# A change to a kernel

A Trainium2 kernel in Tile for eight cores. Each change is traced through the code before it is run; then its result is given, and at the end why.

## The inputs

From the reference program:

~~~python
D_MODEL = 1024
BATCH = 1
SEQ = 512
DEPTH = 2
CHUNK = 64
N_EVEN = (DEPTH + 1) // 2
N_ODD = DEPTH // 2
EPS = 1e-6
POOL_WINDOWS = (2, 4, 8, 16)
POOL_GROUP = D_MODEL // 8
POOL_WIDTH = POOL_GROUP * len(POOL_WINDOWS)
SC_WIDTH = D_MODEL // 2
SC_GROUPS = 8
CONV_WIDTH = 3
AB_IN = POOL_WIDTH + 3 * SC_WIDTH
AB_OUT = POOL_WIDTH + SC_WIDTH
GLA_HEADS = 4
GLA_DK = D_MODEL // 2
GLA_DV = D_MODEL
GLA_HK = GLA_DK // GLA_HEADS
GLA_HV = GLA_DV // GLA_HEADS
GLA_RANK = 16
GLA_TAU = 16.0
GLA_IN = 2 * GLA_DK + 2 * GLA_DV + GLA_RANK
D_FF = 2816
kernel_name = "hybrid_pool_shortconv_gla_convffn"
_drawn_inputs = setup_float32
def setup_float32(seed: int = 0) -> dict:
    key = jax.random.key(0)
    ks = jax.random.split(key, 24)
    nrm = jax.random.normal
    f = jnp.float32
    return {
        "x": nrm(ks[0], (BATCH, SEQ, D_MODEL), f),
        "mix_norm": 1.0 + 0.02 * nrm(ks[1], (DEPTH, D_MODEL), f),
        "ffn_norm": 1.0 + 0.02 * nrm(ks[2], (DEPTH, D_MODEL), f),
        "ab_w_in": nrm(ks[3], (N_EVEN, D_MODEL, AB_IN), f) * D_MODEL ** -0.5,
        "pool_w": nrm(ks[4], (N_EVEN, len(POOL_WINDOWS), POOL_GROUP, POOL_GROUP), f) * POOL_GROUP ** -0.5,
        "pool_b": 0.02 * nrm(ks[5], (N_EVEN, POOL_WIDTH), f),
        "pool_scale": 1.0 + 0.02 * nrm(ks[6], (N_EVEN, POOL_WIDTH), f),
        "sc_conv_w": nrm(ks[7], (N_EVEN, CONV_WIDTH, SC_WIDTH), f) * CONV_WIDTH ** -0.5,
        "sc_conv_b": 0.02 * nrm(ks[8], (N_EVEN, SC_WIDTH), f),
        "ab_w_out": nrm(ks[9], (N_EVEN, AB_OUT, D_MODEL), f) * AB_OUT ** -0.5,
        "gla_w_in": nrm(ks[10], (N_ODD, D_MODEL, GLA_IN), f) * D_MODEL ** -0.5,
        "gla_w_g2": nrm(ks[11], (N_ODD, GLA_RANK, GLA_DK), f) * GLA_RANK ** -0.5,
        "gla_b_g": 0.1 * nrm(ks[12], (N_ODD, GLA_DK), f),
        "gla_norm": 1.0 + 0.02 * nrm(ks[13], (N_ODD, GLA_HV), f),
        "gla_w_out": nrm(ks[14], (N_ODD, GLA_DV, D_MODEL), f) * GLA_DV ** -0.5,
        "ffn_w_up": nrm(ks[15], (DEPTH, D_MODEL, 2 * D_FF), f) * D_MODEL ** -0.5,
        "ffn_conv_w": nrm(ks[16], (DEPTH, CONV_WIDTH, D_FF), f) * CONV_WIDTH ** -0.5,
        "ffn_conv_b": 0.02 * nrm(ks[17], (DEPTH, D_FF), f),
        "ffn_w_down": nrm(ks[18], (DEPTH, D_FF, D_MODEL), f) * D_FF ** -0.5,
        "final_norm": 1.0 + 0.02 * nrm(ks[19], (D_MODEL,), f),
    }
def setup_float32(seed=0):
    import zlib
    import numpy as np
    out = dict(_drawn_inputs(seed))
    spreads = {}
    factors = {'ffn_norm': 2.883,
     'pool_b': 3.753,
     'pool_scale': 4.369,
     'sc_conv_b': 4.108,
     'gla_b_g': 3.266,
     'gla_norm': 6.956,
     'ffn_conv_b': 4.32,
     'final_norm': 2.848}
    for name, (base, spread) in spreads.items():
        noise = np.random.default_rng([zlib.crc32(name.encode()), seed]).standard_normal(out[name].shape)
        drawn = base * np.exp(spread * noise) if base else spread * noise
        out[name] = __import__('jax').numpy.asarray(drawn.astype(out[name].dtype))
    for name, factor in factors.items():
        out[name] = (out[name] * factor).astype(out[name].dtype)
    return out
def setup_inputs():
    return {k: jnp.asarray(v).astype(jnp.bfloat16) for k, v in setup_float32(0).items()}
~~~

## The kernel

This version passes the check below. Parts that the changes do not touch are left out, as marked.

~~~python
import numpy as np
import ml_dtypes
from concourse import mybir
import concourse.bass as bass
G = [list(range(8))]
A = mybir.AluOpType
F = mybir.ActivationFunctionType
BF = mybir.dt.bfloat16
FP = mybir.dt.float32
I32 = mybir.dt.int32
ALL8 = ("core_a", "core_b", "hbm")
QUAD = ("core_a", "core_b")
NP = 2
T = 512 // NP
O = T // 8
NJ = T // 128
NH = 2
HID = ((0, 128), (128, 128), (256, 96))
EPS = 1e-6
def input_shard_spec():
    return {
        "pool_w": (None, QUAD, "hbm", None),
        "pool_b": (None, QUAD),
        "pool_scale": (None, QUAD),
        "sc_conv_w": (None, None, ALL8),
        "sc_conv_b": (None, ALL8),
        "gla_w_g2": (None, None, QUAD),
        "gla_b_g": (None, QUAD),
        "gla_norm": (None, "hbm"),
        "gla_w_out": (None, ALL8, None),
        "ffn_conv_w": (None, None, ALL8),
        "ffn_conv_b": (None, ALL8),
        "ffn_w_down": (None, ALL8, None),
    }
def _tables():
    m = np.arange(128)
    ident = np.eye(128, dtype=np.float32)
    mask = ((m[:, None] // 64 == m[None, :] // 64) & (m[:, None] <= m[None, :])).astype(np.float32)
    cst = np.concatenate([ident, mask], axis=1).astype(ml_dtypes.bfloat16)
    band = np.zeros((8, 128, 272), np.float32)
    lag = m[None, :] - m[:, None]
    for c in range(8):
        w = 2 << (c // 2)
        inside = ((lag >= 0) & (lag < w)).astype(np.float32)
        band[c, :, 0:128] = inside / np.minimum(m[None, :] + 1, w) - ident
        band[c, :, 128:256] = inside / w - ident
        band[c, :, 256:272] = ((lag + 128 < w)[:, 0:16]).astype(np.float32) / w
    return cst, band.astype(ml_dtypes.bfloat16)
class Buf:
    def __init__(self, plan, tag, shape, dt, tile=None, spare=0):
        self.plan, self.tag, self.shape, self.dt, self.tile = plan, tag, shape, dt, tile
        self.spare = spare
    @property
    def t(self):
        if self.tile is None:
            self.tile = self.plan.make(self)
        return self.tile
class Plan:
    LAT = 0.2
    SAME = {"V": 0.13, "S": 0.1, "PE": 0.0, "D": 0.0}
    def __init__(self, pools, slots):
        self.pools, self.slots = pools, slots
        self.ops = []
        self.ahead = 0.0
        self.last = {}
    def make(self, b):
        pool, n = self.slots[b.tag]
        return self.pools[pool].tile(b.shape, b.dt, name=b.tag, tag=b.tag, bufs=n)
    def buf(self, tag, shape, dt, spare=0):
        return Buf(self, tag, shape, dt, spare=spare)
    def op(self, eng, cost, r, w, fn, lat=0.0, at=None):
        i = len(self.ops)
        deps = set()
        def entries(key):
            b, sub = key if isinstance(key, tuple) else (key, None)
            subs = self.last.setdefault(b, {})
            for s_, e in subs.items():
                if sub is None or s_ is None or s_ == sub:
                    yield e
        for key in r:
            for e in entries(key):
                deps.update((j, True) for j in e[0])
        for key in w:
            for e in entries(key):
                deps.update((j, True) for j in e[0])
                deps.update((j, False) for j in e[1])
        for key in r:
            b, sub = key if isinstance(key, tuple) else (key, None)
            self.last[b].setdefault(sub, ([], []))[1].append(i)
        for key in w:
            b, sub = key if isinstance(key, tuple) else (key, None)
            if sub is None:
                self.last[b] = {None: ([i], [])}
            else:
                self.last[b][sub] = ([i], [])
        touched = {k[0] if isinstance(k, tuple) else k for k in (*r, *w)}
        self.ops.append(dict(i=i, eng=eng, cost=cost, lat=lat, deps=[d for d in deps if d[0] != i], fn=fn, at=at, ahead=self.ahead,
                             bufs=[b for b in touched if b.tag]))
        return i
    def run(self, after):
# ... lines 101 to 106 left out
        left = {}
# ... lines 108 to 110 left out
        def gap(a, b, raw):
            if ops[a]["eng"] == ops[b]["eng"]:
                return ops[a]["lat"] + (self.SAME[ops[a]["eng"]] if raw else 0.0)
            return ops[a]["lat"] + self.LAT
        way = [0.0] * n
        for i in reversed(range(n)):
# ... lines 117 to 128 left out
        while done < n:
# ... lines 130 to 142 left out
            assert best, ("the plan cannot go on", [(ops[i]["eng"], [b.tag for b in ops[i]["bufs"] if b not in held]) for i in open_], {t: len(v) for t, v in slots.items()})
            first = min(best)[0]
            eng = ops[min(best)[1]]["eng"]
            s, i = min(((s, i) for s, i in best if s <= first + 0.05 and ops[i]["eng"] == eng), key=lambda e: (-way[e[1]] - ops[e[1]]['ahead'], e[1]))
            o = ops[i]
            start[i] = s
            end = s + o["cost"]
            free[o["eng"]] = end
            for b in o["bufs"]:
                if b not in held:
                    slots[b.tag].remove(min(slots[b.tag]))
                    held.add(b)
                until[b] = max(until.get(b, 0.0), end + o["lat"] + self.LAT)
                left[b] -= 1
                if not left[b]:
                    slots[b.tag].append(until[b])
            open_.discard(i)
            done += 1
            for j, raw in succ[i]:
                ready[j] = max(ready[j], end + gap(i, j, raw))
                missing[j] -= 1
                if not missing[j]:
                    open_.add(j)
        self.start = start
        marks = []
        for i in sorted(range(n), key=lambda i: (start[i], i)):
            o = ops[i]
            got = o["fn"]()
            if o["eng"] == "D" and o["at"] is not None and o["at"] > 0:
                old = [m for m in marks if m[0] <= start[i] - 0.8]
                if old:
                    for g in got:
                        after(g, max(old, key=lambda m: m[0])[1])
            elif o["eng"] in ("V", "S", "PE") and got is not None:
                marks.append((start[i] + o["cost"], got))
def kernel(tc, ins, outs):
    nc = tc.nc
    V, S, P, PE, SP = nc.vector, nc.scalar, nc.gpsimd, nc.tensor, nc.sync
    out = outs[0]
    x = ins["x"]
    cst_np, band_np = _tables()
    cst_d = nc.inline_tensor(cst_np, name="cst_tab")
    band_d = nc.inline_tensor(band_np, name="band_tab")
    ET = mybir.EngineType
    with tc.sbuf_pool(name="w", bufs=1) as wp, tc.sbuf_pool(name="act", bufs=2) as ap_, \
            tc.psum_pool(name="ps", bufs=1) as pp, \
            tc.manual_schedule(engines={ET.PE, ET.Activation, ET.DVE, ET.SP}):
        def wt(shape, dt, name):
            return wp.tile(shape, dt, name=name)
        SLOTS = {"ps": ("ps", 8)}
        SPARE = {"uv": 3, "pd": 1, "ms": 0, "kv": 0, "po": 1}
        plan = Plan({"ps": pp, "sb": ap_}, SLOTS)
        def buf(tag, shape, dt=FP, n=2, pool="sb"):
            SLOTS.setdefault(tag, (pool, n * NP // 2 if pool == "sb" else n))
            return plan.buf(tag, shape, dt)
        def keep(shape, dt, name):
            return Buf(plan, None, shape, dt, wt(shape, dt, name))
        TAB = Buf(plan, None, None, None)
        def op(eng, cost, r, w, fn, lat=0.0, at=None, tab=False):
            return plan.op(eng, cost, [*r, TAB] if tab else r, w, fn, lat, at)
        def table(name, at=None):
            op("S", 1.28, [], [TAB], lambda: S.preload_act_table_set(name), at=at)
        def after(i, *deps):
            for d in deps:
                tc.add_manual_dep(i.ins, d.ins.name,
                                  mybir.DependencyInfo(mybir.DependencyClass.Sync, mybir.DependencyReason.DATA),
                                  reason="pace")
        def vt(n):
            return 0.06 + n * 1.09e-3
        def vp(n):
            return 0.13 + n * 1.06e-3
        def vh(n):
            return 0.06 + n * 0.53e-3
        def sa(n, ptr=0):
            return 0.07 + n * 0.83e-3 + 0.09 * ptr
        def mm(n, count):
            return 0.02 + count * n * 0.49e-3
        H = [keep([128, 8, 256], BF, f"xT{h}") for h in range(2)]
        SP.dma_start_transpose(out=H[0].t[:], in_=x[0, 0:256, :])
        def xT(p, *k):
            t = H[p * T // 256].t
            o = p * T % 256
            return t[:, k[0]:k[1], o:o + T] if k else t[:, :, o:o + T]
        def xB(p):
            return H[p * T // 256]
        stM = keep([16, 128], BF, "stM")
        S.dma_start(out=stM.t[:], in_=ins["mix_norm"][:, :].rearrange("l (m p) -> (l m) p", p=128))
        cst = keep([128, 256], BF, "cst")
        S.dma_start(out=cst.t[:], in_=cst_d[:, :])
        S.preload_act_table_set("natural_log_exp_and_others")
        ident, amask = cst.t[:, 0:128], cst.t[:, 128:256]
        sp_pid = SP.partition_id()
        act_pid = S.partition_id()
        dve_pid = V.partition_id()
        quad = sp_pid // 2
        Win = keep([128, 8, 4, 64], BF, "Win")
        win_d = ins["ab_w_in"][0].rearrange("(k p) (s c) -> p k s c", p=128, s=4)
        for sec in (2, 3):
            S.dma_start(out=Win.t[:, :, sec, :], in_=win_d[:, :, sec, bass.ds(act_pid * 64, 64)])
        for sec in (1, 0):
            SP.dma_start(out=Win.t[:, :, sec, :], in_=win_d[:, :, sec, bass.ds(sp_pid * 64, 64)])
        stA = keep([128, 128], BF, "stA")
        V.memset(stA.t[:], 0.0)
        P.dma_start(out=stA.t[0:3, 64:128], in_=ins["sc_conv_w"][0])
        P.dma_start(out=stA.t[3:4, 64:128], in_=ins["sc_conv_b"][:, :])
        P.dma_start(out=stA.t[4:5, :], in_=ins["pool_b"][:, :])
        P.dma_start(out=stA.t[5:6, :], in_=ins["pool_scale"][:, :])
# ... lines 250 to 260 left out
        WoP = keep([128, 1024], BF, "WoP")
        SP.dma_start(out=WoP.t[:], in_=ins["ab_w_out"][0, bass.ds(quad * 128, 128), :])
        pw = keep([64, 128], BF, "pw")
        SP.dma_start(out=pw.t[:], in_=ins["pool_w"][0, 0])
        band = keep([128, 272], BF, "band")
        SP.dma_start(out=band.t[:], in_=band_d[bass.ds(sp_pid, 1), :, :].rearrange("a p f -> (a p) f"))
        SP.dma_start(out=Wo.t[64:128, :], in_=ins["ab_w_out"][0, bass.ds(sp_pid * 64 + 512, 64), :])
        SP.dma_start_transpose(out=H[1].t[:], in_=x[0, 256:512, :])
        def here(key, at):
            op("D0", 0.0, [], [key], lambda: None, at=at)
# ... lines 271 to 295 left out
        def load(cost, key, fn, at=None):
            if at is not None:
                clock[0] = at
            op("D", cost, [], [key], fn, lat=1.8, at=clock[0])
        def load_up(l, at):
            up = ins["ffn_w_up"][l].rearrange("(k p) n -> p k n", p=128)
            for dst, off in ((Wu[l], 0), (Wv[l], 2816)):
                for kk in range(0, 8, 2):
                    load(0.55, (dst, kk), lambda dst=dst, off=off, kk=kk: [
                        SP.dma_start(out=dst.t[:, kk:kk + 2, :], in_=up[:, kk:kk + 2, bass.ds(sp_pid * 352 + off, 352)])], at)
                    at = None
        def load_down(l):
            for j, (o, n) in enumerate(HID):
                load(0.79, (Wd[l], j), lambda j=j, o=o, n=n: [SP.dma_start(out=Wd[l].t[:n, j, :], in_=ins["ffn_w_down"][l, o:o + n, :])])
        def load_gla(at):
            gw = ins["gla_w_in"][0].rearrange("(k p) n -> p k n", p=128)
            def cols(key, dst, off):
                for kk in (0, 4):
                    load(0.73, (key, (off, kk)), lambda kk=kk: [SP.dma_start(out=dst[:, kk:kk + 4, :], in_=gw[:, kk:kk + 4, off])])
            load(0.45, Wl, lambda: [SP.dma_start(out=Wl.t[:], in_=gw[:, :, 3072:3088])], at)
            load(0.02, Wg2, lambda: [SP.dma_start(out=Wg2.t[:], in_=ins["gla_w_g2"][0])])
            cols(Wr, Wr.t, bass.ds(sp_pid * 128 + 2048, 128))
            cols(Wgv, Wgv.t[:, :, 0:128], bass.ds(sp_pid * 128 + 1024, 128))
            cols(Wgv, Wgv.t[:, :, 128:256], bass.ds((quad * 4 + 1 - sp_pid) * 128 + 1024, 128))
            cols(Wq, Wq.t, bass.ds(quad * 128, 128))
            cols(Wk, Wk.t, bass.ds(quad * 128 + 512, 128))
            load(0.76, Wgo, lambda: [SP.dma_start(out=Wgo.t[:], in_=ins["gla_w_out"][0])])
        load_up(0, 10.0)
        load_down(0)
# ... lines 325 to 327 left out
        def const(shape, dt, name, *fills):
            b = keep(shape, dt, name)
            for sl, v in fills:
                V.memset(b.t[sl], v)
            return b
# ... lines 333 to 348 left out
        def ps(kind, shape, dt=FP):
            return plan.buf("ps", shape, dt, SPARE[kind])
        def load_mixg():
            t = ps("ms", [128, 16], BF)
            op("PE", 0.1, [stM, cst], [t], lambda: PE.transpose(t.t[:], stM.t[:], ident[0:16, 0:16]))
            op("V", 0.08, [t], [(vM, 0)], lambda: V.tensor_copy(out=vM.t[:, 0:8], in_=t.t[:, 0:8]))
            op("V", 0.08, [t], [(vM, 1)], lambda: V.tensor_scalar(out=vM.t[:, 8:16], in0=t.t[:, 8:16], scalar1=0.375, scalar2=None, op0=A.mult))
        dgc = keep([128, 3, 64], BF, "dgc")
        def load_vA():
            t = ps("ms", [128, 128], BF)
            op("PE", 0.1, [stA, cst], [t], lambda: PE.transpose(t.t[:], stA.t[:], ident))
            op("V", 0.08, [t], [vA], lambda: V.tensor_copy(out=vA.t[:], in_=t.t[:, 0:8]))
            for k in range(3):
                op("V", 0.1, [vA], [(dgc, k)], lambda k=k: V.tensor_scalar(
                    out=dgc.t[64:128, k, :], in0=ident[64:128, 64:128], scalar1=vA.t[64:128, k:k + 1], scalar2=None, op0=A.mult))
        dgf = keep([128, 2, 3, 3, 128], BF, "dgf")
        def load_vB():
# ... lines 366 to 370 left out
            def turn():
                for j, (o, n) in enumerate(HID):
                    i = PE.transpose(c.t[:n, j, :], stC.t[:, o:o + n], ident[0:8, 0:8])
                return i
# ... lines 375 to 377 left out
            for l in range(2):
                for j, (o, n) in enumerate(HID):
                    for k in range(3):
                        op("V", 0.16, [(vC, j), cst], [(dgf, (l, j))], lambda l=l, j=j, k=k, n=n: V.tensor_scalar(
                            out=dgf.t[:n, l, j, k, :n], in0=ident[:n, :n], scalar1=vC.t[:n, j, 3 * l + k:3 * l + k + 1], scalar2=None, op0=A.mult))
        xres = [keep([128, 8, O], FP, f"xres{p}") for p in range(NP)]
        pbias = keep([128, 8], FP, "pbias")
        def fold_pool():
            psw = ps("ms", [128, 64], BF)
            op("PE", 0.1, [pw, cst], [psw], lambda: PE.transpose(psw.t[:], pw.t[:], ident[0:64, 0:64]))
            pwT = keep([128, 64], BF, "pwT")
            op("V", 0.16, [psw, vA], [pwT], lambda: V.tensor_scalar(out=pwT.t[:], in0=psw.t[:], scalar1=vA.t[:, 5:6], scalar2=None, op0=A.mult))
            pbs = keep([128, 1], BF, "pbs")
            op("V", 0.13, [vA], [pbs], lambda: V.tensor_scalar(out=pbs.t[:], in0=vA.t[:, 4:5], scalar1=vA.t[:, 5:6], scalar2=0.5, op0=A.mult, op1=A.mult))
            for hh in range(2):
                pc = ps("pd", [64, 512])
                cs = slice(hh * 512, (hh + 1) * 512)
                op("PE", 0.3, [pwT, WoP], [pc], lambda pc=pc, cs=cs: PE.matmul(pc.t[:], lhsT=pwT.t[:], rhs=WoP.t[:, cs], start=True, stop=True))
                if hh:
                    op("S", 0.48, [pc], [(Wo, (0, hh))], lambda pc=pc, cs=cs: S.activation(out=Wo.t[0:64, cs], in_=pc.t[:], func=F.Copy))
                else:
                    op("V", 0.6, [pc], [(Wo, (0, hh))], lambda pc=pc, cs=cs: V.tensor_copy(out=Wo.t[0:64, cs], in_=pc.t[:]))
            psb = ps("ms", [128, 8])
            def bias():
                for m in range(8):
                    i = PE.matmul(psb.t[:, m:m + 1], lhsT=WoP.t[:, m * 128:(m + 1) * 128], rhs=pbs.t[:], start=True, stop=True)
                return i
            op("PE", 0.2, [WoP, pbs], [psb], bias)
            op("V", 0.08, [psb], [pbias], lambda: V.tensor_copy(out=pbias.t[:], in_=psb.t[:]))
        def add_bias():
            ball = keep([128, 8, 8], FP, "ball")
            bsum = keep([128, 8], FP, "bsum")
            op("D", 0.2, [pbias], [ball], lambda: send(ball.t[:], pbias.t[:], "b", repeat="R p m -> S p R m"), lat=0.9)
            op("V", 0.14, [ball], [bsum], lambda: V.tensor_reduce(
                out=bsum.t[:], in_=ball.t[:].rearrange("p r m -> p m r"), op=A.add, axis=mybir.AxisListType.X))
            for p in range(NP):
                op("V", vt(8 * O), [xres[p], bsum], [xres[p]], lambda p=p: V.tensor_tensor(
                    out=xres[p].t[:], in0=xres[p].t[:], in1=bsum.t[:].unsqueeze(2).to_broadcast([128, 8, O]), op=A.add))
        sent = []
        def in_turn():
            t = next(i for i in reversed(nc.cur_bb.bb.instructions) if "HostgenTrigger" in type(i).__name__)
            if sent:
                tc.add_manual_dep(t, sent[-1].name,
                                  mybir.DependencyInfo(mybir.DependencyClass.NoSync, mybir.DependencyReason.DATA), reason="turn")
            sent.append(t)
        def send(out_ap, in_ap, stream, **how):
            with tc.collective(replica_groups=G, shared_outs=[out_ap], sems=1, stream=stream) as cc:
                (r,) = cc.sems
                inc = cc.remote_dma_broadcast_einops(out_ap, in_ap, remote_sem=r, **how)
                in_turn()
                cc.wait_inc(r, inc, acquire=[out_ap])
        MG = 512 // T
        HK = 8 // NH
        def all_to_all(p, part, h):
            y = buf("rs", [128, 8, HK * O], BF, 3 * NH)
            op("D", 1.46 * T / 256 / NH, [(part, g) for g in range(h * HK // MG, (h + 1) * HK // MG)], [y], lambda: send(
                y.t[:], part.t[:, :, h * HK:(h + 1) * HK, :].rearrange("p s m o -> p s (m o)"), f"x{p}{h}",
                rearrange="R p S f -> S p R f"), lat=0.9)
            return y
        def all_gather(p, hn, e, h):
            ks = slice(h * HK, (h + 1) * HK)
            op("D", 1.46 * T / 256 / NH, [(hn, h)], [(e, h)], lambda: send(
                e.t[:, ks, :], hn.t[:, ks, :], f"g{p}{h}", repeat="R p k o -> S p k (R o)"), lat=0.9)
        def rsqrt(st, shape, tag):
            v = buf(tag + "v", shape)
            y = buf(tag + "y", shape)
            a = buf(tag + "a", shape)
            c = 0.06 + shape[1] * 1.1e-3
            op("V", c, [st], [v], lambda: V.tensor_scalar(out=v.t[:], in0=st.t[:], scalar1=EPS, scalar2=None, op0=A.add))
            op("V", c, [v], [y], lambda: V.tensor_scalar(out=y.t[:].bitcast(I32), in0=v.t[:].bitcast(I32), scalar1=-0.5, scalar2=1597463007.0,
                                                        op0=A.mult, op1=A.add))
            op("V", c, [y], [a], lambda: V.tensor_tensor(out=a.t[:], in0=y.t[:], in1=y.t[:], op=A.mult))
            op("V", c, [v, a], [a], lambda: V.tensor_tensor(out=a.t[:], in0=a.t[:], in1=v.t[:], op=A.mult))
            op("V", c, [a], [a], lambda: V.scalar_tensor_tensor(out=a.t[:], in0=a.t[:], scalar=10.0 / 3.0, in1=a.t[:], op0=A.subtract, op1=A.mult))
            op("V", c, [a, y], [y], lambda: V.scalar_tensor_tensor(out=y.t[:], in0=a.t[:], scalar=5.0, in1=y.t[:], op0=A.add, op1=A.mult))
            return y
        def x_sum(p, part, gain, gkey, dt=FP):
            sq = buf("sq", [128, 8, O], BF)
            xg = buf("xg" + str(dt == BF), [128, 8, O], dt)
            xr = xres[p]
            ys = [all_to_all(p, part, h) for h in range(NH)]
            for h, y in enumerate(ys):
                ks = slice(h * HK, (h + 1) * HK)
                sm = ps("ms", [128, HK * O])
                def add_up(sm=sm, y=y):
                    for r in range(8):
                        i = PE.matmul(sm.t[:], lhsT=ident, rhs=y.t[:, r, :], start=r == 0, stop=r == 7)
                    return i
                op("PE", mm(HK * O, 8), [y, cst], [sm], add_up)
                op("V", vt(HK * O), [(xr, h), sm], [(xr, h)], lambda ks=ks, sm=sm: V.tensor_tensor(
                    out=xr.t[:, ks], in0=xr.t[:, ks], in1=sm.t[:].rearrange("p (m o) -> p m o", o=O), op=A.add))
                op("S", sa(HK * O), [(xr, h)], [(sq, h)], lambda ks=ks: S.activation(out=sq.t[:, ks], in_=xr.t[:, ks], func=F.Square))
                op("V", vt(HK * O), [(xr, h), gkey], [(xg, h)], lambda ks=ks: V.tensor_tensor(
                    out=xg.t[:, ks], in0=xr.t[:, ks], in1=gain[:, ks].unsqueeze(2).to_broadcast([128, HK, O]), op=A.mult))
            return sq, xg
        def exchange(p, part, gain, gkey, low=False):
            sq, xg = x_sum(p, part, gain, gkey)
            st = ps("ms", [128, O])
            def stat():
                for m in range(8):
                    i = PE.matmul(st.t[:], lhsT=onesm.t[:], rhs=sq.t[:, m, :], start=m == 0, stop=m == 7)
                return i
            op("PE", 0.05 + O * 4.5e-3, [sq], [st], stat)
            rst = rsqrt(st, [128, O], "n")
            hn = buf("hn", [128, 8, O], BF, 3)
            e = buf("ag", [128, 8, 8 * O], BF, 3)
            for h in range(NH):
                ks = slice(h * HK, (h + 1) * HK)
                op("V", vt(HK * O), [(xg, h), rst], [(hn, h)], lambda ks=ks: V.tensor_tensor(
                    out=hn.t[:, ks], in0=xg.t[:, ks], in1=rst.t[:].unsqueeze(1).to_broadcast([128, HK, O]), op=A.mult))
                all_gather(p, hn, e, h)
            if not low:
                return e
            pl = ps("ms", [16, O])
            def lowrank():
                for k in range(8):
                    i = PE.matmul(pl.t[:], lhsT=Wl.t[:, k, :], rhs=hn.t[:, k, :], start=k == 0, stop=k == 7)
                return i
            op("PE", 0.05 + O * 4.5e-3, [hn, Wl], [pl], lowrank)
            lo = buf("lo", [16, O], BF)
            op("S", sa(O), [pl], [lo], lambda: S.activation(out=lo.t[:], in_=pl.t[:], func=F.Copy))
            lT = buf("lT", [16, 8 * O], BF)
            op("D", 0.1, [lo], [lT], lambda: send(lT.t[:], lo.t[:], f"l{p}", repeat="R p o -> S p (R o)"), lat=0.9)
            return e, lT
        def down(p, ks, wkeys):
            part = buf("part", [128, 8, 8, O], BF, 3)
            for g in range(8 // MG):
                pd = ps("pd", [128, MG, T])
                def mul(g=g, pd=pd):
                    for q in range(MG):
                        for i, (lt, _, rh) in enumerate(ks):
                            r = PE.matmul(pd.t[:, q, :], lhsT=lt(MG * g + q), rhs=rh(), start=i == 0, stop=i == len(ks) - 1)
                    return r
                op("PE", mm(T, MG * len(ks)), [*wkeys, *(b for _, b, _ in ks)], [pd], mul)
                def put(g=g, pd=pd):
                    return (part.t[:, :, MG * g:MG * (g + 1), :].rearrange("p s m o -> p m s o"),
                            pd.t[:].rearrange("p m (s o) -> p m s o", o=O))
                def on_v(put=put):
                    d, s_ = put()
                    return V.tensor_copy(out=d, in_=s_)
                def on_s(put=put):
                    d, s_ = put()
                    return S.activation(out=d, in_=s_, func=F.Copy)
                if g % 2 == 0:
                    op("S", sa(512), [pd], [(part, g)], on_s)
                else:
                    op("V", vt(512), [pd], [(part, g)], on_v)
            return part
        ups = {}
        def mixer(p):
            t0 = p * T
            sq = buf("sqx", [128, 8, T], BF)
            for k0, k1 in ((0, 3), (3, 5)):
                op("V", vh((k1 - k0) * T), [xB(p)], [(sq, k0)], lambda k0=k0, k1=k1: V.tensor_tensor(
                    out=sq.t[:, k0:k1], in0=xT(p, k0, k1), in1=xT(p, k0, k1), op=A.mult))
            op("S", sa(3 * T), [xB(p)], [(sq, 5)], lambda: S.activation(out=sq.t[:, 5:8], in_=xT(p, 5, 8), func=F.Square))
            h = buf("hx", [128, 8, T], BF)
            for k in range(8):
                op("V", 0.07 + T * 0.5e-3, [xB(p), (vM, 0)], [(h, k)], lambda k=k: V.tensor_scalar(
                    out=h.t[:, k, :], in0=xT(p, k, k + 1)[:, 0, :], scalar1=mixg0[:, k:k + 1], scalar2=None, op0=A.mult))
            st = ps("ms", [128, T])
            def stat():
                for k in range(8):
                    i = PE.matmul(st.t[:], lhsT=onesm.t[:], rhs=sq.t[:, k, :], start=k == 0, stop=k == 7)
                return i
            op("PE", (1.2 if p else 1.7) * T / 256, [sq], [st], stat)
            ln = buf("ln", [128, T])
            op("S", sa(T, 1), [st], [ln], lambda: S.activation(out=ln.t[:], in_=st.t[:], func=F.Ln, bias=epsc.t[:]), tab=True)
            r1 = buf("r1", [128, T])
            r2 = buf("r2", [128, T])
            op("S", sa(T), [ln], [r2], lambda: S.activation(out=r2.t[:], in_=ln.t[:], func=F.Exp, scale=-1.0), tab=True)
            op("S", sa(T), [ln], [r1], lambda: S.activation(out=r1.t[:], in_=ln.t[:], func=F.Exp, scale=-0.5), tab=True)
            prt = ps("ms", [128, NJ])
            def turn():
                for j in range(NJ):
                    i = PE.matmul(prt.t[:, j:j + 1], lhsT=r1.t[0:1, j * 128:(j + 1) * 128], rhs=one.t[0:1, 0:1], start=True, stop=True)
                return i
            op("PE", 0.1, [r1], [prt], turn)
            rt = buf("rt", [128, NJ])
            op("V", 0.08, [prt], [rt], lambda: V.tensor_copy(out=rt.t[:], in_=prt.t[:]))
            pc = ps("uv", [128, T])
            def m_cx():
                for k in range(8):
                    i = PE.matmul(pc.t[:], lhsT=Win.t[:, k, 2:4, :].rearrange("p s c -> p (s c)"), rhs=h.t[:, k, :], start=k == 0, stop=k == 7)
                return i
            op("PE", (1.1 if p else 1.7) * mm(T, 8), [h, (Win, 2)], [pc], m_cx)
            sc = buf("sc", [64, T])
            op("V", vt(T), [pc, r2], [sc], lambda: V.tensor_tensor(out=sc.t[:], in0=pc.t[0:64, :], in1=r2.t[0:64, :], op=A.mult))
            op("V", vt(T), [pc, sc], [(cbuf, p)], lambda: V.tensor_tensor(
                out=cbuf.t[64:128, 2 + t0:2 + t0 + T], in0=pc.t[64:128, :], in1=sc.t[:], op=A.mult))
            pb = ps("uv", [128, T])
            def m_b():
                for k in range(8):
                    i = PE.matmul(pb.t[64:128, :], lhsT=Win.t[:, k, 1, :], rhs=h.t[:, k, :], start=k == 0, stop=k == 7)
                return i
            op("PE", 1.2 * mm(T, 8), [h, (Win, 1)], [pb], m_b)
            sb = buf("sb", [128, T])
            op("V", vt(T), [pb, r1], [sb], lambda: V.tensor_tensor(out=sb.t[64:128, :], in0=pb.t[64:128, :], in1=r1.t[64:128, :], op=A.mult))
            pcv = ps("ms", [128, T])
            def m_conv():
                for k in range(3):
                    i = PE.matmul(pcv.t[64:128, :], lhsT=dgc.t[64:128, k, :], rhs=cbuf.t[64:128, t0 + k:t0 + k + T], start=k == 0, stop=k == 2)
                return i
            op("PE", mm(T, 3), [dgc, (cbuf, p), *([(cbuf, p - 1)] if p else [])], [pcv], m_conv)
            z = buf("z", [128, T], BF)
            op("V", vp(T), [pcv, sb, vA], [(z, 1)], lambda: V.scalar_tensor_tensor(
                out=z.t[64:128, :], in0=pcv.t[64:128, :], scalar=vA.t[64:128, 3:4], in1=sb.t[64:128, :], op0=A.add, op1=A.mult))
            pt = ps("uv", [128, NJ, 64])
            def m_pool():
                for j in range(NJ):
                    for k in range(8):
                        i = PE.matmul(pt.t[:, j, :], lhsT=h.t[:, k, j * 128:(j + 1) * 128], rhs=Win.t[:, k, 0, :], start=k == 0, stop=k == 7)
                return i
# ... lines 591 to 596 left out
            def m_band():
                for j in range(NJ):
                    n = p * NJ + j
                    i = PE.matmul(pz.t[:, j * 128:(j + 1) * 128], lhsT=up.t[:, j, :], rhs=band.t[:, 0:128] if n == 0 else band.t[:, 128:256],
                                  start=True, stop=n == 0, skip_group_check=True)
                    if n > 0:
                        prev = up.t[:, j - 1, :] if j else ups[p - 1].t[:, NJ - 1, :]
                        i = PE.matmul(pz.t[:, j * 128:j * 128 + 16], lhsT=prev, rhs=band.t[:, 256:272], start=False, stop=True,
                                      skip_group_check=True)
                return i
            op("PE", 0.08 * NJ, [up, band, *([ups[p - 1]] if p else [])], [pz], m_band)
            op("S", sa(T), [pz], [(z, 0)], lambda: S.activation(out=z.t[0:64, :], in_=pz.t[:], func=F.Copy))
            return down(p, [(lambda m: Wo.t[:, m * 128:(m + 1) * 128], z, lambda: z.t[:])], [Wo])
        def residual(p):
            h = H[p * T // 256]
            o = p * T % 256
            op("V", 0.2, [h], [xres[p]], lambda: V.tensor_copy(out=xres[p].t[:], in_=h.t[:, :, bass.ds(dve_pid * O + o, O)]))
        def ffn(l, p, hn):
            t0 = p * T
            ks = []
            def proj(w, o, n):
                t = ps("uv", [128, T])
                for c in range(NH):
                    def go(c=c):
                        for k in range(c * HK, (c + 1) * HK):
                            i = PE.matmul(t.t[:n, :], lhsT=w.t[:, k, o:o + n], rhs=hn.t[:, k, :], start=k == 0, stop=k == 7)
                        return i
                    op("PE", mm(T, HK), [(hn, c), w, t], [t], go)
                return t
            for j, (o, n) in enumerate(HID):
# ... lines 627 to 630 left out
                def conv(pcv=pcv, ub=ub, j=j, n=n):
                    for k in range(3):
                        i = PE.matmul(pcv.t[:n, :], lhsT=dgf.t[:n, l, j, k, :n], rhs=ub.t[:, t0 + k:t0 + k + T], start=k == 0, stop=k == 2)
                    return i
                op("PE", mm(T, 3), [(dgf, (l, j)), (ub, p), *([(ub, p - 1)] if p else [])], [pcv], conv)
                g = buf("ge", [128, T], BF, 4)
                op("S", sa(T, 1), [pcv, (vC, j)], [g], lambda g=g, pcv=pcv, j=j, n=n: S.activation(
# ... lines 638 to 644 left out
        NCH = T // 64
        state = {"n": 0, "sb": None}
        def gla(p, h, lT):
            def proj(w, n=128):
                t = ps("uv", [128, T])
                for c in range(NH):
                    def go(c=c):
                        for k in range(c * HK, (c + 1) * HK):
                            i = PE.matmul(t.t[:n, :], lhsT=w.t[:, k, :], rhs=h.t[:, k, :], start=k == 0, stop=k == 7)
                        return i
                    op("PE", mm(T, HK), [(h, c), w, t], [t], go)
                return t
            zr = ps("ms", [128, T])
# ... lines 658 to 684 left out
                def val(j=j, pv=pv):
                    for k in range(8):
                        i = PE.matmul(pv.t[:], lhsT=h.t[:, k, j * 128:(j + 1) * 128], rhs=Wgv.t[:, k, :], start=k == 0, stop=k == 7)
                    return i
# ... lines 689 to 700 left out
            def ch(t):
                return t.t[:].rearrange("p (n t) -> p n t", t=64)
# ... lines 703 to 705 left out
            for j in range(NJ):
# ... lines 707 to 715 left out
                def intra(j=j, at=at, tok=tok):
                    for hv in range(2):
                        i = PE.matmul(po[hv].t[:, tok], lhsT=vts[j].t[:, hv * 128:(hv + 1) * 128], rhs=at.t[:], start=j == 0,
                                      stop=False, skip_group_check=True)
                    return i
                op("PE", 0.13, [at, vts[j], *po], po, intra)
                for cc in range(2):
# ... lines 723 to 725 left out
                    if n > 0:
                        def inter(sb=state["sb"], tk=tk):
                            for hv in range(2):
                                i = PE.matmul(po[hv].t[:, tk], lhsT=sb.t[:, hv * 128:(hv + 1) * 128], rhs=qi.t[:, tk], start=False,
                                              stop=True, skip_group_check=True)
                            return i
                        op("PE", 0.07, [state["sb"], qi, *po], po, inter)
                    if n < 7:
                        pkv = ps("kv", [128, 256])
                        cs = slice(cc * 64, cc * 64 + 64)
                        op("PE", 0.14, [kt, vts[j]], [pkv], lambda pkv=pkv, kt=kt, j=j, cs=cs: PE.matmul(
                            pkv.t[:], lhsT=kt.t[cs, :], rhs=vts[j].t[cs, :], start=True, stop=True))
                        nf, of = st_f[n % 2], st_f[(n + 1) % 2]
                        if n == 0:
                            op("V", vt(256), [pkv], [nf], lambda nf=nf, pkv=pkv: V.tensor_copy(out=nf.t[:], in_=pkv.t[:]))
                        else:
                            op("V", vp(256), [pkv, of, e1], [nf], lambda nf=nf, of=of, pkv=pkv, tk=tk: V.scalar_tensor_tensor(
                                out=nf.t[:], in0=of.t[:], scalar=e1.t[:, tk][:, 63:64], in1=pkv.t[:], op0=A.mult, op1=A.add))
                        sb = buf("sbf", [128, 256], BF, 3)
                        op("S", sa(256), [nf], [sb], lambda nf=nf, sb=sb: S.activation(out=sb.t[:], in_=nf.t[:], func=F.Copy))
                        state["sb"] = sb
            so = buf("so", [128, 2, T], BF)
            for hv in range(2):
                op("S", sa(T), [po[hv]], [(so, hv)], lambda hv=hv: S.activation(out=so.t[:, hv], in_=po[hv].t[:], func=F.Square))
            pss = ps("ms", [128, T])
            def ssq():
                for hv in range(2):
                    i = PE.matmul(pss.t[:], lhsT=ones256.t[:], rhs=so.t[:, hv], start=hv == 0, stop=hv == 1)
                return i
            op("PE", mm(T, 2), [so], [pss], ssq)
            ro = buf("ro", [128, T])
            op("S", sa(T, 1), [pss], [ro], lambda: S.activation(out=ro.t[:], in_=pss.t[:], func=F.Ln, bias=epsc.t[:]), tab=True)
            op("S", sa(T), [ro], [ro], lambda: S.activation(out=ro.t[:], in_=ro.t[:], func=F.Exp, scale=-0.5), tab=True)
            op("V", vt(T), [po[0], sg], [sg], lambda: V.tensor_tensor(out=sg.t[:], in0=po[0].t[:], in1=sg.t[:], op=A.mult))
            og = buf("og", [128, T], BF)
            op("V", vt(T), [sg, ro], [og], lambda: V.tensor_tensor(out=og.t[:], in0=sg.t[:], in1=ro.t[:], op=A.mult))
            return down(p, [(lambda m: Wgo.t[:, m * 128:(m + 1) * 128], og, lambda: og.t[:])], [Wgo])
        def final(p, part):
            sq, xg = x_sum(p, part, fing, (vB, 0), BF)
            st = ps("ms", [O, 1])
            def stat():
                for m in range(8):
                    i = PE.matmul(st.t[:], lhsT=sq.t[:, m, :], rhs=onesm.t[:, 0:1], start=m == 0, stop=m == 7)
                return i
            op("PE", 0.1, [sq], [st], stat)
            pt = ps("pd", [O, 1024], BF)
            def turn():
                for m in range(8):
                    i = PE.transpose(pt.t[:, m * 128:(m + 1) * 128], xg.t[:, m, :], ident)
                return i
            op("PE", 0.6, [xg, cst], [pt], turn)
            rst = rsqrt(st, [O, 1], "f")
            fo = keep([O, 1024], BF, f"fo{p}")
            e = buf("fin", [O, 8, 1024], BF, 1)
            op("V", 0.42, [pt, rst], [(fo, 0)], lambda: V.tensor_scalar(
                out=fo.t[:, 0:512], in0=pt.t[:, 0:512], scalar1=rst.t[:, 0:1], scalar2=None, op0=A.mult))
            op("S", sa(512, 1), [pt, rst], [(fo, 1)], lambda: S.activation(
                out=fo.t[:, 512:1024], in_=pt.t[:, 512:1024], func=F.Copy, scale=rst.t[:, 0:1]))
            for h in range(2):
                cs = slice(h * 512, (h + 1) * 512)
                op("D", 0.73 * T / 256, [(fo, h)], [(e, h)], lambda h=h, cs=cs: send(
                    e.t[:, :, cs], fo.t[:, cs], f"o{p}{h}", repeat="R p f -> S p R f"), lat=0.9)
                op("D", 0.78 * T / 256, [(e, h)], [], lambda cs=cs: [SP.dma_start(
                    out=out[0, p * T:(p + 1) * T, cs].rearrange("(r t) d -> t r d", t=O), in_=e.t[:, :, cs])], lat=2.0)
        load_mixg()
        load_vA()
        fold_pool()
        LEAD = 6.0
        def each(step):
            r = []
            base = plan.ahead
            for p in range(NP):
                plan.ahead = base - LEAD * p
                r.append(step(p))
            plan.ahead = base
            return r
        hs = each(lambda p: mixer(p))
        plan.ahead = -30.0
        each(residual)
        add_bias()
        load_vB()
        plan.ahead = 0.0
        hs = each(lambda p: exchange(p, hs[p], ffng[0], (vB, 0)))
        table("gelu_and_others", 18.0)
        hs = each(lambda p: ffn(0, p, hs[p]))
        hs = each(lambda p: exchange(p, hs[p], mixg1, (vM, 1), low=True))
        table("natural_log_exp_and_others")
        hs = each(lambda p: gla(p, *hs[p]))
        hs = each(lambda p: exchange(p, hs[p], ffng[1], (vB, 0)))
        table("gelu_and_others")
        hs = each(lambda p: ffn(1, p, hs[p]))
        each(lambda p: final(p, hs[p]))
        plan.run(after)
~~~

## The check

Each version is built for the chip and then run in the instruction-level simulator with its race detector on. The run must end, and the outputs must be finite and agree with the reference within bounds. A version can fail by a data race, a semaphore race, a deadlock, NaN or inf, wrong values, a read of memory that it has not written, or a refusal by the build. The simulator fills memory that was never written with NaN and refuses most reads of bytes that still belong to an earlier tile. Tile gives a tile its slot at its first write; tiles of one tag take their slots in the order in which the code first writes them, while other ready work may be reordered; a deadlock over slots is found when the kernel is built.

## Change 1, to the kernel above

~~~diff
--- before.py
+++ after.py
@@ -10,11 +10,11 @@
 I32 = mybir.dt.int32
 ALL8 = ("core_a", "core_b", "hbm")
 QUAD = ("core_a", "core_b")
-NP = 2
+NP = 4
 T = 512 // NP
 O = T // 8
 NJ = T // 128
-NH = 2
+NH = 1
 HID = ((0, 128), (128, 128), (256, 96))
 EPS = 1e-6
 def input_shard_spec():
@@ -790,7 +790,7 @@
         load_mixg()
         load_vA()
         fold_pool()
-        LEAD = 6.0
+        LEAD = 2.0
         def each(step):
             r = []
             base = plan.ahead
~~~

### Trace

1. The diff, hunk by hunk.
   - `NP = 4`: T=128, O=16, NJ=1, MG=4, NCH=2. This alters every piece shape, and `SLOTS.setdefault(tag, (pool, n * NP // 2 ...))` now gives 2n slots.
   - `NH = 1`: HK=8. One exchange per piece on `x{p}0` and `g{p}0`; `rs` asks n=3.
   - `LEAD = 2.0`: `plan.ahead` is 0, -2, -4, -6 over the pieces. Only the plan's order moves.

2. Do slices of x stay inside H? `H[p * T // 256]` gives 0,0,1,1 and `o = p * T % 256` gives 0,128,0,128. In `residual` the largest start is 7·16+128=240, and 16 columns end at 256. It fits.

3. Does the all-to-all wait for all of `part`? `range(h * HK // MG, (h + 1) * HK // MG)` is 0..1, and `down` writes g=0 and g=1. `pd` is [128,4,128] FP, 2048 B, one bank. Each q finishes its chain before the next q sends `start`. The Trainium skill (PSUM) says `first_mm` clears bits and not data, so finished columns survive. `sm` is 128 FP columns. Closed.

4. Do the gather and projections agree? `ks` is 0:8, writing `(e, 0)`; `proj` runs c=0 only, k=0..7, `start` at 0 and `stop` at 7. `lowrank` reads all of `hn`, whose single key is written by h=0. Closed.

5. History at piece edges. `m_band`, p=0: n=0, first table, `stop=True`. p=1: `prev = ups[0].t[:, 0, :]`, the 128 tokens before. p=3: `ups[2]`. The op names `ups[p - 1]`. `m_conv` at p=3 reads columns 384+k up to 514 at most, with `(cbuf, p - 1)` as a read key; two columns of lag need only the preceding piece. Closed.

6. GLA. With NJ=1, `intra` has `start=True` over all 128 columns, then `inter` adds. `state["sb"]` passes from piece to piece, and each `sbf` is an op key. The index line for n is left out. Could four pieces holding two `po` banks each exhaust eight banks? `SPARE` reserves one for `po`, but the admission test in `run` is left out, so this stays undecided.

7. Does the SBUF total still fit? Where count doubles and T halves, tags keep their bytes. Three do not shrink: `fin` [16,8,1024] BF is 16,384 B whatever O is, and n=1 now gives two slots instead of one (+16,384); `fo{p}` is four tiles of 2,048 instead of two (+4,096); `sbf` is six of 512 instead of three (+1,536). Growth is 22,016 B. Fewer partitions save nothing: the bytes of a partition are reserved.

8. Kept tiles, in bytes. xT 8,192; stM, cst, Win, stA 5,120; Wo, WoP, pw, band 4,896; up and down weights 22,528+12,288; GLA weights 12,800; dgc and dgf 4,992; xres 2,048; ball and small 480; fo 8,192. Together 81,536. Sizes read from uses: cbuf 1,028, st_f 2,048, the two ones tiles 512. Sum 85,124.

9. Rotating tiles. rs 12,288, ag 12,288, part 12,288; sq, xg pair, hn 5,632; rsqrt scratch 1,152; lo and lT 1,152: 44,800. Mixer: sqx and hx 16,384, ln, r1, r2 6,144, sc and sb 4,096, rt and z 1,152: 27,776. ge 2,048. so, ro, og, sbf and sg (taken as FP) 10,240. fin 32,768. Sum 117,632; with step 8, 202,756.

10. The Trainium skill (SBUF) gives about 208 KiB usable after the descriptor scratch, and this kernel issues `P.dma_start`. That leaves about 10,100 B for tiles whose creation is left out but whose uses are printed: `ub` for three chunks at about 1,028 each, 3,084; `ups` 512; `qi` 1,024; `kt`, `at` up to 2,048 each; `e1` up to 2,048; `vts` at least 1,024; three hidden products per piece, 3,072. These are about 14,900 B, giving about 217,600, over by some 5 KiB before the other GLA intermediates, stC and the vector tables. Before the change the same count is under 196,000, with room for them: consistent with a pass. The creations being left out, the margin is an estimate.

11. Remaining places. `final`: `pt` [16,1024] BF is 2,048 B, one bank; the out rows are 128 = 8·16. Streams grow with p; the Trainium skill does not say how many streams are allowed.

12. Forecast: indices, keys and PSUM groups follow the new sizes. The fault weighing most is space: the doubled `fin` and `fo` push the SBUF total past the limit on every schedule, met at the build. A `po` deadlock in the plan is only possible.

Verdict before the run: the build refuses it (chance of passing: 27 in 100).

### Result

The version was refused by the build.

~~~text
ValueError: Not enough space for pool "act" with 140.875 kb per partition, max_allocated=0 in MemoryType.SB. There was 119.28125 kb per partition left
Pool allocated at kernel.py:217
~~~

## Trying a fix

Step 7 found it: `act` needs 140.875 KiB against 119.28125 left, 22,112 bytes short. `fin` gained 16,384 and `fo` 4,096 under `NP = 4`. Halving `fin`, rotating `fo`, and giving short-lived `sqx` two slots must cover the rest: 24,576 bytes in all.

~~~diff
--- before.py
+++ after.py
@@ -527,5 +527,5 @@
         def mixer(p):
             t0 = p * T
-            sq = buf("sqx", [128, 8, T], BF)
+            sq = buf("sqx", [128, 8, T], BF, 1)
             for k0, k1 in ((0, 3), (3, 5)):
                 op("V", vh((k1 - k0) * T), [xB(p)], [(sq, k0)], lambda k0=k0, k1=k1: V.tensor_tensor(
@@ -776,6 +776,5 @@
             op("PE", 0.6, [xg, cst], [pt], turn)
             rst = rsqrt(st, [O, 1], "f")
-            fo = keep([O, 1024], BF, f"fo{p}")
-            e = buf("fin", [O, 8, 1024], BF, 1)
+            fo = buf("fo", [O, 1024], BF, 1)
             op("V", 0.42, [pt, rst], [(fo, 0)], lambda: V.tensor_scalar(
                 out=fo.t[:, 0:512], in0=pt.t[:, 0:512], scalar1=rst.t[:, 0:1], scalar2=None, op0=A.mult))
@@ -784,8 +783,9 @@
             for h in range(2):
                 cs = slice(h * 512, (h + 1) * 512)
-                op("D", 0.73 * T / 256, [(fo, h)], [(e, h)], lambda h=h, cs=cs: send(
-                    e.t[:, :, cs], fo.t[:, cs], f"o{p}{h}", repeat="R p f -> S p R f"), lat=0.9)
-                op("D", 0.78 * T / 256, [(e, h)], [], lambda cs=cs: [SP.dma_start(
-                    out=out[0, p * T:(p + 1) * T, cs].rearrange("(r t) d -> t r d", t=O), in_=e.t[:, :, cs])], lat=2.0)
+                e = buf("fin", [O, 8, 512], BF, 1)
+                op("D", 0.73 * T / 256, [(fo, h)], [e], lambda h=h, cs=cs, e=e: send(
+                    e.t[:], fo.t[:, cs], f"o{p}{h}", repeat="R p f -> S p R f"), lat=0.9)
+                op("D", 0.78 * T / 256, [e], [], lambda cs=cs, e=e: [SP.dma_start(
+                    out=out[0, p * T:(p + 1) * T, cs].rearrange("(r t) d -> t r d", t=O), in_=e.t[:])], lat=2.0)
         load_mixg()
         load_vA()
~~~

`act` falls to 124.875 KiB and the room for it rises to 127.28125, so the space fault closes with 2.4 KiB to spare. Each `e` is bound in its lambdas. The two-slot tags are released by operations that need no slot of a later piece, so they add no evident deadlock. What weighs against a pass is a fault hidden so far: PSUM slots in the plan with four pieces, or the number of streams and semaphores. Chance of passing: 66 in 100.

The patched version passed the check.

The run confirms that the build takes the patched version and that its outputs pass, though not on a chip. It cures the shortage and keeps the four pieces. `fin` and `fo` alone would fall 1,632 B short, so `sqx` is needed as well; no run tested one hunk alone. Its price is fewer places to write: later pieces must wait for slots of `fin`, `fo` and `sqx` to be released. The text before the patch leaves out that `sbf` grew too, by 1,536 B; its six slots are another place to trim.

## Why change 1 failed

`n * NP // 2` doubles an `act` tag's slots when `NP` goes from 2 to 4. That is free only where the tile halves. `fin` holds 8·O·1024 elements over O partitions, so fewer tokens save partitions and no bytes of one. Before the change the same formula gave it one slot, and `fo` had two kept tiles.

On a chip. The build refuses this version, so no program exists and nothing reaches a chip.

The trace in hindsight. Step 7 decided it: `fin`, `fo` and `sbf` do grow. Its sum is false: "Three do not shrink" and "Growth is 22,016 B". The passing kernel fitted and this one is 22,112 B over, so growth is at least 22,112. With slots padded to 32 B, `rt`, `fv`, `fy` and `fa` gain 256 B, for 22,272 over the printed tiles. Step 7 also passed over `at`, `kt` and `vts`, whose uses span 128 tokens before and after; their slot counts are not printed, so their growth stays open.

Step 10 rested on left-out creations and partly on guessed sizes; its excess of about 5 KiB was counted before further tiles, so it is only a partial sum beside the 21.59375 KiB of the message. Step 6's doubt about `po` rested on left-out lines of `run`; the patched version keeps four pieces and eight PSUM slots and passes, so no deadlock follows there. The stream doubt of step 11 closes the same way, since the patched version keeps every stream.

To carry over. When a change raises the number of pieces and a slot count is multiplied by it, list the tiles whose bytes do not shrink with the piece, padded small ones and kept per-piece tiles included, and add their growth to the SBUF total.
